# A change to a kernel

A Trainium2 kernel in raw Bass. Each change is traced through the code before it is run; then its result is given, and at the end why.

## The inputs

From the reference program:

~~~python
D_MODEL = 1024
BATCH = 1
SEQ = 256
DEPTH = 1
MIX_WIDTH = D_MODEL
PLE_DIM = 256
DA_WIDTH = MIX_WIDTH // 2
DA_HEADS = 4
DA_V_DIM = DA_WIDTH // DA_HEADS
DA_HEAD_DIM = DA_V_DIM // 2
ROT_DIM = DA_HEAD_DIM // 4
ROPE_THETA = 500000.0
Q_BLOCK = 128
HG_WIDTH = MIX_WIDTH - DA_WIDTH
HG_HEADS = 4
HG_KEY_DIM = HG_WIDTH // HG_HEADS
HG_VAL_DIM = HG_WIDTH // HG_HEADS
CHUNK = 64
D_FF = 2816
CONV_WIDTH = 3
EPS = 1e-6
IN_SPLIT_SIZES = (
    DA_HEADS * 2 * DA_HEAD_DIM,
    DA_HEADS * 2 * DA_HEAD_DIM,
    DA_HEADS * DA_V_DIM,
    HG_HEADS * HG_KEY_DIM,
    HG_HEADS * HG_KEY_DIM,
    HG_HEADS * HG_KEY_DIM,
    HG_HEADS * HG_VAL_DIM,
    HG_HEADS * HG_VAL_DIM,
)
IN_COLS = sum(IN_SPLIT_SIZES)
IN_SPLIT_POINTS = tuple(int(c) for c in np.cumsum(IN_SPLIT_SIZES)[:-1])
HEAD_DIM = 64
FOX_HEADS = 8
DSA_HEADS = 8
IDX_HEADS = 8
IDX_DIM = 32
TOPK_MAX = 256
ROPE_FRACTION = 4
N_SUBLAYERS = 3
NORM_EPS = 1e-6
FOX_WIDTH = FOX_HEADS * HEAD_DIM
def setup_inputs(seed=0):
    out = dict(first_inputs(seed))
    for name, value in second_inputs(seed + 1).items():
        if name != "x":
            out[name + "_2"] = value
    return out
def setup_inputs(seed=0):
    import zlib
    import numpy as np
    out = dict(_drawn_inputs(seed))
    spreads = {}
    factors = {'lam_q1': 8.0,
     'lam_k2': 2.871,
     'hg_lb_gamma': 3.599,
     'hg_norm_g': 2.838,
     'ffn_conv_b': 5.91,
     'norm_ple_g': 7.328,
     'ada_b_2': 3.561,
     'norm_g_2': 4.03,
     'fox_f_bias_2': 64.0,
     'fox_qk_g_2': 8.0,
     'dsa_qk_g_2': 8.0}
    for name, (base, spread) in spreads.items():
        noise = np.random.default_rng([zlib.crc32(name.encode()), seed]).standard_normal(out[name].shape)
        drawn = base * np.exp(spread * noise) if base else spread * noise
        out[name] = jnp.asarray(drawn.astype(out[name].dtype))
    for name, factor in factors.items():
        out[name] = (out[name] * factor).astype(out[name].dtype)
    return out
~~~

## The kernel

This version passes the check below. Parts that the changes do not touch are left out, as marked.

~~~python
from contextlib import ExitStack
import numpy as np
import concourse.bass as bass
from concourse import mybir
ALU = mybir.AluOpType
ACT = mybir.ActivationFunctionType
F32 = mybir.dt.float32
F32R = mybir.dt.float32r
I32 = mybir.dt.int32
AXX = mybir.AxisListType.X
P = 128
S = 256
TT = S // P
D = 1024
KT = D // P
FF = 2816
FSTEP = FF // 256
# ... lines 18 to 24 left out
THETA = 500000.0
IN1, OUT1, FFN1, PLE, PGATE = 0, 16, 20, 53, 54
FFN2, IN2, BRANCH, OUT2, FFN3, CHUNKS = 58, 91, 110, 114, 118, 151
# ... lines 28 to 52 left out
def constants():
# ... lines 54 to 59 left out
    for name, period, half in (("rotA", 64, 8), ("rotI", 32, 4)):
        for m in range(P):
            if m % period < half:
                part(name)[m + half, m] = -1.0
            elif m % period < 2 * half:
# ... lines 65 to 72 left out
    f_a = np.float32(THETA) ** (-np.arange(8, dtype=np.float32) / np.float32(8))
    f_i = np.float32(THETA) ** (-np.arange(0, 8, 2, dtype=np.float32) / np.float32(8))
    for m in range(P):
        if m % 64 < 16:
            part("freq")[m, 0] = f_a[m % 8]
# ... lines 78 to 80 left out
def two_blocks(nc, A, out):
    with ExitStack() as ctx:
# ... lines 83 to 87 left out
        def sem(name):
            if name not in sems:
                sems[name] = ctx.enter_context(nc.semaphore(name))
            return sems[name]
# ... lines 92 to 98 left out
        oh = sb("oh", [KT, S], F32R)
# ... lines 100 to 137 left out
        psW = psX[:, 0:3, :]
# ... lines 139 to 186 left out
        f_t, f_g, f_a = take(2, S), take(2, S), take(2, S)
# ... lines 188 to 213 left out
        def _(sp):
# ... lines 215 to 221 left out
            def rows2(b, w, r0):
                rows = slice(r0, r0 + 256) if isinstance(r0, int) else bass.ds(r0, 256)
                return [(kview(raw[b % 3], 2), w[rows, :].rearrange("(k p) n -> p k n", p=P))]
            def coldyn(b, w, c0):
                if isinstance(c0, int):
# ... lines 227 to 265 left out
                load(OUT1 + j, cols(OUT1 + j, A["w_out"][0], 256 * j))
            adaw = A["ada_w_2"][0].rearrange("(k p) n -> p k n", p=P)
            def ada_unit(u):
                if not (isinstance(u, int) and u == 0):
                    sp.wait_ge(sem("ada0_used"), u)
                c0 = 256 * u if isinstance(u, int) else bass.ds(256 * u, 256)
                src = adaw[:, :, 256 * u:256 * u + 256] if isinstance(u, int) else adaw[:, :, c0]
                sp.dma_start(kview(adar[0], KT), src).then_inc(sem("ada0_loaded"), 16)
            def ada_group(g, r):
                if r == 0:
                    sp.wait_ge(sem("ada0_used"), ADA_UNITS + g)
                elif not (isinstance(g, int) and g == 0):
                    sp.wait_ge(sem("ada1_used"), g)
                c0 = 256 * ADA_UNITS + 512 * g
                src = adaw[:, 4 * r:4 * r + 4, c0:c0 + 512] if isinstance(g, int) else adaw[:, 4 * r:4 * r + 4, bass.ds(c0, 512)]
                sp.dma_start(kview(adar[r], 4), src).then_inc(sem(f"ada{r}_loaded"), 16)
            def ffn(b, w1, w3, w2, ada):
                load(b, cols(b, w1, 0))
                load(b + 1, cols(b + 1, w3, 0))
                if ada:
                    ada(0, 0)
                def step(i):
                    for n, chunk in enumerate((coldyn(b + 2, w1, 256 * i + 256), coldyn(b + 3, w3, 256 * i + 256),
                                               rows2(b + 4, w2, 256 * i))):
                        load(b + 2 + n, chunk, i)
                        if ada:
                            ada(i, n + 1)
                if ada:
                    step(0)
                    step(1)
                with sp.Fori(2 if ada else 0, FSTEP - 2) as i:
                    step(i)
                step(FSTEP - 2)
# ... lines 299 to 305 stand in the diff
                    if n < 3:
# ... lines 307 to 315 stand in the diff
            ada_unit(9)
            for j in range(4):
                load(PGATE + j, cols(PGATE + j, A["w_ple_gate"][0], 256 * j))
                if j == 2:
# ... lines 320 to 328 stand in the diff
                if what == "misc":
# ... lines 330 to 335 stand in the diff
            for j in range(4):
                load(OUT2 + j, cols(OUT2 + j, A["w_out_2"][0], 256 * j))
            ffn(FFN3, *(A[f"ffn2_{w}_2"][0] for w in ("w1", "w3", "w2")), None)
            o_v = out[0].rearrange("(t p) d -> p t d", p=P)
            for t in range(TT):
                sp.wait_ge(sem("out_ready"), t + 1)
                sp.dma_start(o_v[:, t, :], xtok[:, t, :]).then_inc(sem("stored"), 16)
            sp.wait_ge(sem("stored"), 32)
        def raw_count(b, i=0):
            extra = sum(len(MISC[m]) - 1 for m in range(2) if b >= IN2 + 6 + m and (b - IN2 - 6 - m) % 3 == 0)
            return 16 * (b // 3 + 1 + extra) + 16 * i
        @block.scalar
        def _(act):
            a_ = nc.scalar
            def hi(b, i=0):
                if isinstance(i, int) and b + 3 * i >= CHUNKS:
                    return
                act.wait_ge(sem(f"raw{b % 3}"), raw_count(b, i))
                if b >= RING:
                    act.wait_ge(sem("wt_used"), b - 2 + 3 * i)
                a_.copy(whi[b % 3][:, :], raw[b % 3][:, :]).then_inc(sem("hi_ready"), 1)
            def norm(m, need, p, shift):
                act.wait_ge(sem("x_ready"), need)
                for half in range(2):
                    v = slice(4 * half, 4 * half + 4)
                    a_.activation(nb[:, v, :], xT[:, v, :], ACT.Square).then_inc(sem("sq_ready"), 1)
                act.wait_ge(sem("mean_ready"), m + 1)
                a_.activation(rootv[:, :], psS[:, 0:S], ACT.Sqrt, bias=eps).then_inc(sem("root_ready"), 1)
                if p is None:
                    return
                for k in range(KT):
                    act.wait_ge(sem("hs_ready"), KT * p + k + 1)
                    a_.activation(hh[:, k, :], nb[:, k, :], ACT.Identity,
# ... lines 369 to 371 left out
            a_.copy(xT[:, 4:8, :], accv[:, 4:8, :]).then_inc(sem("x_copy"), 1)
            hi(0)
            hi(1)
            norm(0, 2, 0, lambda k: zero)
            act.wait_ge(sem("p_tr"), 1)
            a_.copy(pTh[:, :, :], psW[:, 2, :].rearrange("p (k s) -> p k s", k=2)).then_inc(sem("p_hi"), 1)
# ... lines 378 to 383 left out
            a_.activation(condT, colB("c", 0, 8), ACT.Silu).then_inc(sem("act_set"), 1)
# ... lines 385 to 388 left out
            for j, (what, c0) in enumerate(IN1_COLS):
                hi(IN1 + j + 2)
                bank = psW[:, j % 3, :]
                half = (j % 2) * 2
                two = bank.rearrange("p (a s) -> p a s", a=2)
                act.wait_ge(sem("wt_used"), IN1 + j + 1)
# ... lines 395 to 400 left out
                elif what == "g":
                    a_.activation(gT[:, half:half + 2, :], two, ACT.Sigmoid).then_inc(sem("gsig_ready"), 1)
                elif what == "hv":
                    a_.copy(hvt[:, :, (j % 2) * 256:(j % 2) * 256 + 256], two).then_inc(sem("in1_read_act"), 1)
                elif what in ("dq", "dk"):
                    a_.copy((qT if what == "dq" else kT)[:, half:half + 2, :], two).then_inc(sem("in1_read_act"), 1)
                elif what == "dv":
                    a_.copy(dvt[:, :, (j % 2) * 256:(j % 2) * 256 + 256], two).then_inc(sem("in1_read_act"), 1)
# ... lines 409 to 412 left out
                a_.activation(lf[:, d, :], lf[:, d, :], ACT.Ln, bias=lb[:, d:d + 1],
                              scale=omlb[:, d:d + 1]).then_inc(sem("lf_ready"), 1)
            for n in range(len(LEVELS) + 1):
                act.wait_ge(sem("lev_diff"), n + 1)
                a_.activation(qk[n % 2], qk[n % 2], ACT.Exp).then_inc(sem("lev_exp"), 1)
            def head_norm(tag, src, step, o_ready, per_half):
                for half in range(2):
                    act.wait_ge(sem(o_ready), per_half * (half + 1))
                    a_.activation(hn_sq[:, 2 * half:2 * half + 2, :], src(half), ACT.Square).then_inc(sem(f"{tag}_sq"), 1)
                for half in range(2):
                    act.wait_ge(sem(f"{tag}_mean"), half + 1)
                    a_.activation(hn_rt[:, 2 * half:2 * half + 2, :], psA[:, half, :].rearrange("p (a s) -> p a s", a=2),
                                  ACT.Sqrt, bias=eps).then_inc(sem(f"{tag}_root"), 1)
                for half in range(2):
                    act.wait_ge(sem(f"{tag}_of"), half + 1)
                    at = step + 2 * half
                    a_.copy(oh[:, at:at + 2, :], hn_of[:, 2 * half:2 * half + 2, :]).then_inc(sem(f"{tag}_ohi"), 1)
            head_norm("hg", lambda h: psW[:, h, :].rearrange("p (a s) -> p a s", a=2), 4, "hg_o", 1)
            for n in range(8):
                h, qt = n // 2, n % 2
                act.wait_ge(sem("da_max"), n + 1)
                if n >= 2:
                    act.wait_ge(sem("da_pt"), n - 1)
                for m in range(2):
                    a_.activation(da_p[n % 2][:, m, :], psX[:, 2 * (n % 2) + m, 0:256], ACT.Exp,
                                  bias=da_s[:, 16 + 2 * n + m:17 + 2 * n + m], scale=0.125,
                                  accum_out=da_s[:, 32 + 2 * n + m:33 + 2 * n + m]).then_inc(sem("da_exp"), 1)
                act.wait_ge(sem("da_pt"), n + 1)
                if h >= 2:
                    act.wait_ge(sem("da_oh"), h - 1)
                a_.copy(da_w[h % 2][:, :, P * qt:P * qt + P],
                        psA[:, n % 2, 0:256].rearrange("p (k q) -> p k q", k=2)).then_inc(sem("da_wt"), 1)
# ... lines 445 to 483 stand in the diff
                hi(PGATE + j + 2)
                act.wait_ge(sem("wt_used"), PGATE + j + 1)
                if j >= 2:
                    act.wait_ge(sem("x_ready"), 8 + j - 1)
                a_.activation(f_s[:, j % 2, :], psW[:, j % 3, :], ACT.Sigmoid).then_inc(sem("pg_sig"), 1)
# ... lines 489 to 495 stand in the diff
                if n:
                    act.wait_ge(sem("in2_read_dve"), n)
                a_.activation(m_rt[:, 0:width], psS[:, 0:width], ACT.Sqrt, bias=eps).then_inc(sem("m_root"), 1)
            for j, (what, c0) in enumerate(IN2_COLS):
                hi(IN2 + j + 2)
                if 1 <= j <= 7:
                    head_rms(j - 1, 256 if j == 7 else 512)
                act.wait_ge(sem("wt_used"), IN2 + j + 1)
                bank = psW[:, j % 3, :]
                two = bank.rearrange("p (a s) -> p a s", a=2)
                if what in ("fq", "fk", "dq") or (what, c0) == ("misc", 0):
                    w = 256 if what == "misc" else 512
                    if j >= 1:
                        act.wait_ge(sem("m_mean"), j)
                    a_.activation(m_sq[:, 0:w], bank[:, 0:w], ACT.Square).then_inc(sem("m_sq"), 1)
                    if what == "misc":
                        a_.copy(ikT, bank[:, 256:512]).then_inc(sem("misc_act"), 1)
                elif what == "misc":
                        a_.copy(iwt, psA[:, 1, 0:16].rearrange("p (t c) -> p t c", t=2)).then_inc(sem("misc_act"), 1)
                        a_.copy(dvt2, psA[:, 1, 128:256].rearrange("p (t c) -> p t c", t=2)).then_inc(sem("misc_act"), 1)
                elif what == "iq":
                    a_.copy(iqT, two).then_inc(sem("in2_read_act"), 1)
                elif what == "fv":
                    a_.copy(fvt[:, :, c0 - 1024:c0 - 768], two).then_inc(sem("in2_read_act"), 1)
                elif what in ("ga", "gb"):
                    k = 2 * ((j - 11) % 4)
                    a_.activation((gaS if what == "ga" else gbS)[:, k:k + 2, :], two, ACT.Sigmoid).then_inc(sem("in2_read_act"), 1)
            act.wait_ge(sem("ff_x"), 1)
            a_.activation(lgs[1][0:8, :], lgs[0][0:8, :], ACT.Abs).then_inc(sem("ff_act"), 1)
            act.wait_ge(sem("ff_act"), 1)
            a_.activation(lgs[1][0:8, :], lgs[1][0:8, :], ACT.Exp, scale=-1.0).then_inc(sem("ff_act"), 1)
            act.wait_ge(sem("ff_act"), 2)
            a_.activation(lgs[1][0:8, :], lgs[1][0:8, :], ACT.Ln, bias=one[0:8, :]).then_inc(sem("ff_act"), 1)
            def softmax_heads(tag, base):
                for h in range(8):
                    for qt in range(2):
                        act.wait_ge(sem(f"{tag}_max"), 2 * h + qt + 1)
                        if h >= 2:
                            act.wait_ge(sem(f"{tag}_pt"), h - 1)
                        v = m_p[h % 2][:, 0:128] if qt == 0 else m_p[h % 2][:, 128:384]
                        c = 2 * h + qt
                        a_.activation(v, v, ACT.Exp, bias=m_s[:, 32 + c:33 + c], scale=1.0,
                                      accum_out=m_s[:, 64 + c:65 + c]).then_inc(sem(f"{tag}_exp"), 1)
                    act.wait_ge(sem(f"{tag}_pt"), h + 1)
                    if h >= 2:
                        act.wait_ge(sem(f"{tag}_pv"), h - 1)
                    a_.copy(m_w[h % 2], psA[:, h % 2, 0:384]).then_inc(sem(f"{tag}_wt"), 1)
                for c in range(2):
                    act.wait_ge(sem(f"{tag}_pv"), 4 * c + 4)
                    dst = slice(4 * base + 2 * c, 4 * base + 2 * c + 2)
                    a_.copy(oh[:, dst, :], psA[:, 2 + c, :].rearrange("p (a s) -> p a s", a=2)).then_inc(sem(f"{tag}_ohi"), 1)
            softmax_heads("fox", 0)
            scale_i = 32 ** -0.5
            for qt in range(2):
                act.wait_ge(sem("ix_dots"), qt + 1)
                if qt == 1:
                    act.wait_ge(sem("ix_sum"), 1)
                w = 2 * P * (qt + 1)
                a_.activation(reluv[:, 0:4 * w].rearrange("p (a b) -> p a b", a=4), psA[:, :, 0:w], ACT.Relu,
                              scale=scale_i).then_inc(sem("ix_relu"), 1)
            softmax_heads("dsa", 1)
            for c in range(2):
                hi(BRANCH + 2 * c + 2)
                hi(BRANCH + 2 * c + 3)
                for t in range(2):
                    act.wait_ge(sem("mg_ready"), 2 * c + t + 1)
                    k = 4 * c + 2 * t
                    a_.copy(hh[:, k:k + 2, :], mg).then_inc(sem("mg_hi"), 1)
            for j in range(4):
# ... lines 565 to 571 stand in the diff
            a_.copy(xtok[:, 1, :], psA[:, 2:4, :].rearrange("p a b -> p (a b)")).then_inc(sem("out_ready"), 1)
        @block.vector
        def _(dve):
            v_ = nc.vector
            chain = [0, 0, 0]
            def link(ins):
                chain[0] += 1
                ins.then_inc(sem("dve_link"), 1)
                dve.wait_ge(sem("dve_link"), chain[0] + chain[1] * chain[2])
            def lo(b, i=0):
                if isinstance(i, int) and b + 3 * i >= CHUNKS:
                    return
                dve.wait_ge(sem("hi_ready"), b + 1 + 3 * i)
                v_.tensor_tensor(wlo[b % 3][:, :], raw[b % 3][:, :], whi[b % 3][:, :].bitcast(F32),
                                 ALU.subtract).then_inc(sem("lo_ready"), 1)
            def norm(m, p, gain, shift):
                dve.wait_ge(sem("root_ready"), m + 1)
                link(v_.reciprocal(rstd[:, :], rootv[:, :]))
                def low(k):
                    dve.wait_ge(sem("hhi_ready"), KT * p + k + 1)
                    v_.scalar_tensor_tensor(hl[:, k, :], nb[:, k, :], shift(k), hh[:, k, :].bitcast(F32),
                                            ALU.add, ALU.subtract).then_inc(sem("hlo_ready"), 1)
                for k in range(KT):
                    dst, s = (nb, "hs_ready") if p is not None else (xT, "x_ready")
                    v_.scalar_tensor_tensor(dst[:, k, :], xT[:, k, :], gain(k), rstd[:, :],
                                            ALU.mult, ALU.mult).then_inc(sem(s), 1)
                    if p is not None and k:
                        low(k - 1)
                if p is not None:
                    low(KT - 1)
            v_.memset(ones1k[:, :], 1.0 / D)
            v_.memset(ones128[:, :], 1.0 / P)
            v_.memset(ones[:, :], 1.0)
# ... lines 605 to 617 left out
            lo(0)
            lo(1)
# ... lines 620 to 623 left out
            v_.tensor_tensor(pTl[:, :, :], psW[:, 2, :].rearrange("p (k s) -> p k s", k=2), pTh[:, :, :].bitcast(F32),
# ... lines 625 to 661 left out
            for j, (what, c0) in enumerate(IN1_COLS):
                lo(IN1 + j + 2)
                half = (j % 2) * 2
                two = psW[:, j % 3, :].rearrange("p (a s) -> p a s", a=2)
# ... lines 666 to 668 left out
                elif what == "hq":
                    dve.wait_ge(sem("wt_used"), IN1 + j + 1)
# ... lines 671 to 688 left out
            def diffs(n):
# ... lines 690 to 700 left out
                B = LEVELS[n - 1]
# ... lines 702 to 706 left out
                nb_ = P // B
                for r in range(1):
                    mf = f0[:, :, :, H:H + 1].broadcast_to([P, 8, nb_, H])
                    mb = b0[:, :, :, H:H + 1].broadcast_to([P, 8, nb_, H])
# ... lines 711 to 714 left out
            def scaled(n):
# ... lines 716 to 722 left out
                B = LEVELS[n - 1]
# ... lines 724 to 764 left out
            def head_norm(tag, src, gain, step, silu):
# ... lines 766 to 774 left out
                for half in range(2):
                    dve.wait_ge(sem(f"{tag}_ohi"), half + 1)
                    at = step + 2 * half
                    v_.tensor_tensor(ol[:, at:at + 2, :], hn_of[:, 2 * half:2 * half + 2, :], oh[:, at:at + 2, :].bitcast(F32),
                                     ALU.subtract).then_inc(sem(f"{tag}_olo"), 1)
            head_norm("hg", lambda h: psW[:, h, :].rearrange("p (a s) -> p a s", a=2), colA("hgnorm"), 4, True)
# ... lines 781 to 788 left out
            for n in range(4):
# ... lines 790 to 793 left out
                rotary(x, x, psW[:, n % 3, :].rearrange("p (a s) -> p a s", a=2), 0, 2,
# ... lines 795 to 809 left out
            for j in range(4):
                lo(OUT1 + j + 2)
                dve.wait_ge(sem("wt_used"), OUT1 + j + 1)
                x = xT[:, 2 * j:2 * j + 2, :]
                v_.tensor_tensor(x, x, psW[:, j % 3, :].rearrange("p (a s) -> p a s", a=2), ALU.add).then_inc(sem("x_ready"), 1)
            gatep = psW[:, 0, :].rearrange("p (a s) -> p a s", a=2)
            upp = psW[:, 1, :].rearrange("p (a s) -> p a s", a=2)
            def conv(f, nb_, i, first):
                dve.wait_ge(sem("wt_used"), nb_ + 1 + 3 * i)
                if first:
                    dve.wait_ge(sem("ge_ready"), FSTEP * f + i + first)
                for t in range(2):
                    def tap(j):
                        if isinstance(i, int):
                            return colsA[:, 22 * j + 2 * (i + first) + t:22 * j + 2 * (i + first) + t + 1]
                        return colsA[:, bass.ds(2 * i + (22 * j + 2 * first + t), 1)]
                    ft = f_t[:, t, :]
# ... lines 827 to 829 left out
                ins.then_inc(sem("conv_ready"), 1)
            def ada_unit(u):
                dve.wait_ge(sem("ada0_loaded"), 16 * u + 16)
                if isinstance(u, int) and u == 0:
# ... lines 834 to 841 left out
                                                      ALU.mult, ALU.add)
                    if k < KT - 1:
                        link(ins)
                ins.then_inc(sem("ada0_used"), 1)
            def ada_part(g, r):
                if r == 0:
                    dve.wait_ge(sem("ada0_loaded"), 16 * (g + ADA_UNITS) + 16)
                    dve.wait_ge(sem("ada_sum"), g + ADA_UNITS + 1)
                else:
                    dve.wait_ge(sem("ada1_loaded"), 16 * g + 16)
                    dve.wait_ge(sem("ada0_used"), g + ADA_UNITS + 1)
                w = kview(adar[r], 4)
                for k in range(4):
                    c = condT[:, 4 * r + k:4 * r + k + 1]
                    if r == 0 and k == 0:
                        ins = v_.tensor_scalar(adacc[:, :], w[:, k, :], c, None, ALU.mult)
                    else:
                        ins = v_.scalar_tensor_tensor(adacc[:, :], w[:, k, :], c, adacc[:, :], ALU.mult, ALU.add)
                    if k < 3:
                        link(ins)
                ins.then_inc(sem(f"ada{r}_used"), 1)
            def modulation(pieces, c0, c1):
                dve.wait_ge(sem("ada_sum"), pieces + 1)
                link(v_.tensor_tensor(modT[:, c0:c1], psS[:, 256 + c0:256 + c1], colB("ada_b", c0, c1 - c0), ALU.add))
            def hidden(f, nb_, i, first):
                dve.wait_ge(sem("wt_used"), nb_ + 1 + 3 * i)
                dve.wait_ge(sem("ge_ready"), FSTEP * f + 1 + i + first)
                if f > 0 or first:
                    dve.wait_ge(sem("flo_ready"), FSTEP * f + i + first)
                v_.tensor_tensor(f_a, f_g, upp, ALU.mult).then_inc(sem("actf_ready"), 1)
            def hidden_lo(f, i, first):
                dve.wait_ge(sem("fhi_ready"), FSTEP * f + 1 + i + first)
# ... lines 874 to 891 stand in the diff
                if f == 0:
# ... lines 893 to 898 stand in the diff
                with dve.Fori(0, FSTEP - 2) as i:
                    chain[2] = i
                    step(f, b, i)
                assert chain[0] - start == links, (chain[0] - start, links)
                chain[0], chain[1], chain[2] = start + links * (FSTEP - 2), 0, 0
                step(f, b, FSTEP - 2)
                if f == 1:
# ... lines 906 to 912 stand in the diff
                        x = xT[:, 4 * c:4 * c + 4, :]
                        v_.tensor_tensor(x, x, accv[:, 4 * c:4 * c + 4, :], ALU.add).then_inc(sem("x_ready"), 1)
                else:
                    for k in range(KT):
                        v_.scalar_tensor_tensor(xT[:, k, :], accv[:, k, :], gate(k), xT[:, k, :], ALU.mult,
                                                ALU.add).then_inc(sem("x_ready"), 1)
            norm(1, 1, lambda k: colA("norm_ffn", k), lambda k: zero)
            ffn(FFN1, 0, None)
            norm(2, 2, lambda k: colA("norm_ple", k), lambda k: zero)
            lo(PLE + 2)
            for j in range(4):
                lo(PGATE + j + 2)
                dve.wait_ge(sem("pg_sig"), j + 1)
                dve.wait_ge(sem("wt_used"), PLE + 1)
                v = slice(2 * j, 2 * j + 2)
                sg = f_s[:, j % 2, :].rearrange("p (a s) -> p a s", a=2)
                link(v_.tensor_tensor(sg, sg, accv[:, v, :], ALU.mult))
                v_.tensor_tensor(xT[:, v, :], xT[:, v, :], sg, ALU.add).then_inc(sem("x_ready"), 1)
                ada_unit(10 + j)
            dve.wait_ge(sem("root_ready"), 4)
            modulation(ADA_UNITS, 0, 2 * ADA_UNITS)
            norm(3, None, lambda k: colA("final", k), None)
            def gains(s):
                v_.scalar_tensor_tensor(gain2[:, 8 * s:8 * s + 8], modT[:, 24 * s + 8:24 * s + 16], 1.0,
                                        colB("norm_g", 8 * s, 8), ALU.add, ALU.mult)
                gate = modT[:, 24 * s + 16:24 * s + 24]
                link(v_.tensor_scalar(gate, gate, 1.0 if s == 1 else 0.5, None, ALU.mult))
            gains(0)
            norm(4, 3, lambda k: gain2[:, k:k + 1], lambda k: modT[:, k:k + 1])
            ffn(FFN2, 1, lambda k: modT[:, 16 + k:17 + k])
            gains(1)
            gains(2)
            norm(5, 4, lambda k: gain2[:, 8 + k:9 + k], lambda k: modT[:, 24 + k:25 + k])
            def normed(n):
# ... lines 947 to 953 left out
                v_.scalar_tensor_tensor(dst, psW[:, n % 3, 0:w], gain, m_rt[:, 0:w], ALU.mult, ALU.mult).then_inc(sem("in2_read_dve"), 1)
            for j, (what, c0) in enumerate(IN2_COLS):
                lo(IN2 + j + 2)
                if 1 <= j <= 7:
                    normed(j - 1)
                if (what, c0) == ("misc", 1):
                    dve.wait_ge(sem("wt_used"), IN2 + j + 1)
# ... lines 961 to 977 left out
            def softmax_heads(tag, bias0, bias1):
                for h in range(8):
# ... lines 980 to 982 left out
                    bank = psW[:, h % 3, :]
# ... lines 984 to 994 left out
            def out_lo(tag, base):
                for c in range(2):
                    dve.wait_ge(sem(f"{tag}_ohi"), c + 1)
                    dst = slice(4 * base + 2 * c, 4 * base + 2 * c + 2)
                    v_.tensor_tensor(ol[:, dst, :], psA[:, 2 + c, :].rearrange("p (a s) -> p a s", a=2),
                                     oh[:, dst, :].bitcast(F32), ALU.subtract).then_inc(sem(f"{tag}_olo"), 1)
# ... lines 1001 to 1028 left out
            for c in range(2):
                lo(BRANCH + 2 * c + 2)
                lo(BRANCH + 2 * c + 3)
                dve.wait_ge(sem("wt_used"), BRANCH + 2 * c + 2)
# ... lines 1033 to 1046 left out
            for j in range(4):
                lo(OUT2 + j + 2)
                dve.wait_ge(sem("wt_used"), OUT2 + j + 1)
                for t in range(2):
                    k = 2 * j + t
                    v_.scalar_tensor_tensor(xT[:, k, :], psW[:, j % 3, 256 * t:256 * t + 256], modT[:, 40 + k:41 + k],
                                            xT[:, k, :], ALU.mult, ALU.add).then_inc(sem("x_ready"), 1)
            norm(6, 5, lambda k: gain2[:, 16 + k:17 + k], lambda k: modT[:, 48 + k:49 + k])
            ffn(FFN3, 2, lambda k: modT[:, 64 + k:65 + k])
        @block.tensor
        def _(pe):
# ... lines 1058 to 1069 left out
            def gemm(b, bank, xh, xl, i=0, first=None, done="wt_used"):
                have(b, i)
                for t in range(2):
                    for k in range(KT):
                        if first is not None and t == 0:
                            pe.wait_ge(sem("hlo_ready"), KT * first + k + 1)
# ... lines 1076 to 1078 left out
            def gemm_tok(b, bank):
# ... lines 1080 to 1084 left out
                ins.then_inc(sem("wt_used"), 1)
# ... lines 1086 to 1103 left out
            for k in range(2):
                for t in range(TT):
                    ins = pe.transpose(psW[:, 2, 256 * k + P * t:256 * k + P * t + P], ptok[:, t, P * k:P * k + P], ident)
            ins.then_inc(sem("p_tr"), 1)
            for j, (what, c0) in enumerate(IN1_COLS):
                if j == 2:
                    pe.wait_ge(sem("p_lo"), 1)
                if j >= 3:
# ... lines 1112 to 1114 left out
                    elif r < 8:
# ... lines 1116 to 1118 left out
                if what in ("hv", "dv"):
                    gemm_tok(IN1 + j, psW[:, j % 3, :])
                else:
                    gemm(IN1 + j, psW[:, j % 3, :], hh, hl, first=0 if j == 0 else None)
# ... lines 1123 to 1137 left out
            for h in range(4):
                for t in range(TT):
                    ins = pe.matmul(psW[:, h // 2, 256 * (h % 2):256 * (h % 2) + 256], hvt[:, t, P * h:P * h + P],
# ... lines 1141 to 1150 left out
            for n in range(4):
# ... lines 1152 to 1154 left out
                pe.matmul(psW[:, n % 3, :], rotA, x, start=True, stop=True).then_inc(sem("rot1"), 1)
# ... lines 1156 to 1182 left out
                        ins = pe.matmul(psA[:, 2 + h // 2, 256 * (h % 2):256 * (h % 2) + 256], dvt[:, kt, P * h:P * h + P],
                                        da_w[h % 2][:, kt, :], start=(kt == 0 and h % 2 == 0), stop=(kt == 1), skip_group_check=True)
                    ins.then_inc(sem("da_oh"), 1)
            head_means("da")
            pe.wait_ge(sem("hg_olo"), 2)
            pe.wait_ge(sem("da_olo"), 2)
            for j in range(4):
                if j == 3:
                    pe.wait_ge(sem("x_ready"), 3)
                gemm(OUT1 + j, psW[:, j % 3, :], oh, ol)
            def down(b, i, f, first):
                have(b, i)
                pe.wait_ge(sem("flo_ready"), FSTEP * f + i + first)
                for o in range(KT):
                    for k in range(2):
                        ins = mm3(accv[:, o, :], (b, 2), lambda w: w[:, k, P * o:P * o + P], oh[:, k, :], ol[:, k, :], False, False)
                ins.then_inc(sem("wt_used"), 1)
            def ada_sums(sem_used, u, n):
                pe.wait_ge(sem(sem_used), (u if sem_used == "ada0_used" else u - ADA_UNITS) + 1)
                c0 = 256 + (2 * u if n == 2 else 4 * u - 2 * ADA_UNITS)
                for k in range(n):
                    dst = psS[:, c0 + k:c0 + k + 1] if isinstance(u, int) else psS[:, bass.ds(c0 + k, 1)]
                    ins = pe.matmul(dst, adacc[:, P * k:P * k + P], ones[:, 0:1], start=True, stop=True,
                                    skip_group_check=True)
                ins.then_inc(sem("ada_sum"), 1)
            def ffn(b, f, norm_m, p, acc_free):
                mean(norm_m)
                pe.wait_ge(sem(acc_free[0]), acc_free[1])
                pe.wait_ge(sem("small_set"), 1)
                for a in range(4):
                    pe.matmul(psA[:, a, :], zeros[:, :], zeros[:, 0:1].broadcast_to([P, 512]), start=True, stop=False, skip_group_check=True)
                gemm(b, psW[:, 0, :], hh, hl, first=p)
                gemm(b + 1, psW[:, 1, :], hh, hl)
# ... lines 1216 to 1232 stand in the diff
            pe.wait_ge(sem("x_ready"), 8)
            have(PLE)
            for o in range(KT):
                for k in range(2):
                    ins = mm3(accv[:, o, :], (PLE, 2), lambda w: w[:, k, P * o:P * o + P], pTh[:, k, :], pTl[:, k, :],
                              o % 2 == 0 and k == 0, k == 1)
            ins.then_inc(sem("wt_used"), 1)
            mean(2)
            for j in range(4):
                if j == 3:
                    pe.wait_ge(sem("pg_sig"), 1)
                gemm(PGATE + j, psW[:, j % 3, :], hh, hl, first=2 if j == 0 else None)
                if j:
                    ada_sums("ada0_used", 9 + j, 2)
            ada_sums("ada0_used", 13, 2)
            mean(3)
            ffn(FFN2, 1, 4, 3, ("x_ready", 12))
            mean(5)
            def head_mean(n):
                w = 256 if IN2_COLS[n][0] == "misc" else 512
                pe.wait_ge(sem("m_sq"), n + 1)
                if n:
                    pe.wait_ge(sem("m_root"), n)
                pe.matmul(psS[:, 0:w], mean64, m_sq[:, 0:w], start=True, stop=True).then_inc(sem("m_mean"), 1)
            for j, (what, c0) in enumerate(IN2_COLS):
                b = IN2 + j
                bank = psW[:, j % 3, :]
                if j >= 3:
                    r = j - 3
                    if r <= 6:
                        pe.wait_ge(sem("in2_read_dve"), r + 1)
                        if r == 6:
                            pe.wait_ge(sem("misc_act"), 1)
                    elif r > 7:
# ... lines 1267 to 1269 left out
                elif (what, c0) == ("misc", 1):
# ... lines 1271 to 1280 left out
                    ins.then_inc(sem("wt_used"), 1)
                else:
                    gemm(b, bank, hh, hl, first=4 if j == 0 else None)
# ... lines 1284 to 1296 left out
            def softmax_heads(tag, score, v_of, prev):
                def sc(h):
                    if h >= 3:
                        pe.wait_ge(sem(f"{tag}_max"), 2 * (h - 3) + 2)
                    score(h, psW[:, h % 3, :]).then_inc(sem(f"{tag}_sc"), 1)
# ... lines 1302 to 1359 left out
            for j in range(4):
# ... lines 1361 to 1364 left out
                for o in range(4):
                    for k in range(4):
                        ins = mm3(psA[:, 2 * br + o // 2, 256 * (o % 2):256 * (o % 2) + 256], (b, 4),
                                  lambda w: w[:, k, P * o:P * o + P], oh[:, 4 * br + k, :], ol[:, 4 * br + k, :],
                                  k == 0 and o % 2 == 0, k == 3)
                ins.then_inc(sem("wt_used"), 1)
            pe.wait_ge(sem("mg_lo"), 4)
            for j in range(4):
                if j == 3:
                    pe.wait_ge(sem("x_ready"), 30)
                gemm(OUT2 + j, psW[:, j % 3, :], hh, hl)
            ffn(FFN3, 2, 6, 5, ("mg_lo", 4))
# ... lines 1377 to 1402 left out
~~~

## The check

Each version is built for the chip and then run in the instruction-level simulator with its race detector on. The run must end, and the outputs must be finite and agree with the reference within bounds. A version can fail by a data race, a semaphore race, a deadlock, NaN or inf, wrong values, a read of memory that it has not written, or a refusal by the build. The simulator fills memory that was never written with NaN and refuses most reads of bytes that still belong to an earlier tile.

## Change 1, to the kernel above

~~~diff
--- before.py
+++ after.py
@@ -299,7 +299,7 @@
                 load(b + 32, rows2(b + 32, w2, 256 * (FSTEP - 1)))
             sp.wait_ge(sem("x_ready"), 3)
             def units(i, n):
-                if n == 2 and not (isinstance(i, int) and i < 2):
+                if n == 3 and not (isinstance(i, int) and i < 2):
                     ada_unit(i - 1)
             def groups(i, n):
                 if isinstance(i, int) and i == 0:
@@ -307,9 +307,8 @@
                         ada_unit(11 + n)
                     else:
                         ada_group(0, 0)
-                elif n == 2 and not (isinstance(i, int) and i == 1):
-                    ada_group(i - 1, 0)
-                    ada_group(i - 1, 1)
+                elif n >= 2 and not (isinstance(i, int) and i == 1):
+                    ada_group(i - 1, n - 2)
             ada_unit(0)
             ffn(FFN1, A["w_ffn_gate"][0], A["w_ffn_up"][0], A["w_ffn_down"][0], units)
             load(PLE, [(kview(raw[PLE % 3], 2), A["w_ple"][0].rearrange("(k p) n -> p k n", p=P))])
@@ -320,9 +319,8 @@
                     ada_unit(10)
             ada_group(0, 1)
             ffn(FFN2, *(A[f"ffn1_{w}_2"][0] for w in ("w1", "w3", "w2")), groups)
-            for g in (9, 10):
-                ada_group(g, 0)
-                ada_group(g, 1)
+            ada_group(9, 0)
+            ada_group(9, 1)
             wi = A["w_in_2"][0]
             for j, (what, c0) in enumerate(IN2_COLS):
                 n = IN2 + j
@@ -330,6 +328,9 @@
                     load(n, [(kview(raw[n % 3], KT)[:, :, at:at + w], chunk_src(wi, c, w)) for at, c, w in MISC[c0]])
                 else:
                     load(n, cols(n, wi, c0))
+                if j == 1:
+                    ada_group(10, 0)
+                    ada_group(10, 1)
             for j in range(4):
                 w = A["w_br_fox_2" if j % 2 == 0 else "w_br_dsa_2"][0]
                 load(BRANCH + j, [(kview(raw[(BRANCH + j) % 3], 4), chunk_src(w, 512 * (j // 2), 512))])
@@ -445,39 +446,38 @@
             head_norm("da", lambda h: psA[:, 2 + h, :].rearrange("p (a s) -> p a s", a=2), 0, "da_oh", 2)
             for j in range(4):
                 hi(OUT1 + j + 2)
-            def ffn(b, f, glu):
-                def gate(nb_, i, first):
-                    hi(nb_ + 2, i)
-                    if glu:
-                        act.wait_ge(sem("conv_ready"), FSTEP * f + 1 + i + first)
+            def ffn(b, f):
+                def gate(i):
+                    if f == 0:
+                        act.wait_ge(sem("conv_ready"), i + 1)
                     else:
-                        act.wait_ge(sem("wt_used"), nb_ + 1 + 3 * i)
-                    if f > 0 or first:
-                        act.wait_ge(sem("actf_ready"), FSTEP * f + i + first)
-                    if glu:
-                        a_.activation(f_g, f_t, ACT.Gelu).then_inc(sem("ge_ready"), 1)
-                    else:
-                        a_.activation(f_g, psW[:, 0, :].rearrange("p (a s) -> p a s", a=2), ACT.Silu).then_inc(sem("ge_ready"), 1)
-                def down(nb_, i, first):
-                    hi(nb_ + 2, i)
-                    act.wait_ge(sem("actf_ready"), FSTEP * f + 1 + i + first)
-                    act.wait_ge(sem("wt_used"), nb_ + 1 + 3 * i)
+                        act.wait_ge(sem("wt_used"), b + 3 * i + (1 if isinstance(i, int) and i == 0 else 0))
+                    a_.activation(f_g, f_t if f == 0 else psW[:, 0, :].rearrange("p (a s) -> p a s", a=2),
+                                  ACT.Gelu if f == 0 else ACT.Silu).then_inc(sem("ge_ready"), 1)
+                def hidden_hi(i):
+                    act.wait_ge(sem("actf_ready"), FSTEP * f + i + 1)
                     a_.copy(oh[:, 0:2, :], f_a).then_inc(sem("fhi_ready"), 1)
-                gate(b, 0, 0)
+                def step(i):
+                    hi(b + 5, i)
+                    act.wait_ge(sem("actf_ready"), FSTEP * f + i + 1)
+                    gate(i + 1)
+                    hi(b + 6, i)
+                    hi(b + 7, i)
+                    act.wait_ge(sem("wt_used"), b + 5 + 3 * i)
+                    hidden_hi(i + 1)
+                hi(b + 2)
+                if f:
+                    act.wait_ge(sem("actf_ready"), FSTEP * f)
+                gate(0)
                 hi(b + 3)
-                act.wait_ge(sem("actf_ready"), FSTEP * f + 1)
-                a_.copy(oh[:, 0:2, :], f_a).then_inc(sem("fhi_ready"), 1)
+                hi(b + 4)
+                hidden_hi(0)
                 with act.Fori(0, FSTEP - 2) as i:
-                    gate(b + 2, i, 1)
-                    hi(b + 5, i)
-                    down(b + 4, i, 1)
-                gate(b + 29, 0, 10)
-                hi(b + 32)
-                down(b + 31, 0, 10)
-                hi(b + 34)
+                    step(i)
+                step(FSTEP - 2)
             norm(1, 6, 1, lambda k: zero)
             a_.preload_act_table(ACT.Gelu)
-            ffn(FFN1, 0, True)
+            ffn(FFN1, 0)
             norm(2, 8, 2, lambda k: zero)
             hi(PLE + 2)
             for j in range(4):
@@ -489,7 +489,7 @@
             norm(3, 12, None, None)
             norm(4, 20, 3, lambda k: modT[:, k:k + 1])
             a_.preload_act_table(ACT.Silu)
-            ffn(FFN2, 1, False)
+            ffn(FFN2, 1)
             norm(5, 28, 4, lambda k: modT[:, 24 + k:25 + k])
             def head_rms(n, width, post=None):
                 act.wait_ge(sem("m_mean"), n + 1)
@@ -565,7 +565,7 @@
                 hi(OUT2 + j + 2)
             norm(6, 36, 5, lambda k: modT[:, 48 + k:49 + k])
             a_.preload_act_table(ACT.Silu)
-            ffn(FFN3, 2, False)
+            ffn(FFN3, 2)
             act.wait_ge(sem("out_tr"), 1)
             a_.copy(xtok[:, 0, :], psA[:, 0:2, :].rearrange("p a b -> p (a b)")).then_inc(sem("out_ready"), 1)
             act.wait_ge(sem("out_tr"), 2)
@@ -874,18 +874,18 @@
                 dve.wait_ge(sem("actf_ready"), FSTEP * f + 1 + i + first)
                 v_.tensor_tensor(ol[:, 0:2, :], f_a, oh[:, 0:2, :].bitcast(F32), ALU.subtract).then_inc(sem("flo_ready"), 1)
             def step(f, b, i):
-                lo(b + 4, i)
                 if f == 0:
                     conv(f, b + 2, i, 1)
+                lo(b + 5, i)
                 if f == 1:
                     ada_part(i, 0)
-                lo(b + 5, i)
                 hidden(f, b + 3, i, 1)
+                lo(b + 6, i)
                 if f == 0:
                     ada_unit(i)
                 if f == 1:
                     ada_part(i, 1)
-                lo(b + 6, i)
+                lo(b + 7, i)
                 hidden_lo(f, i, 1)
             def ffn(b, f, gate):
                 lo(b + 2)
@@ -893,6 +893,7 @@
                     conv(f, b, 0, 0)
                 lo(b + 3)
                 hidden(f, b + 1, 0, 0)
+                lo(b + 4)
                 hidden_lo(f, 0, 0)
                 links, start = [11, 6, 0][f], chain[0]
                 chain[1] = links
@@ -906,7 +907,6 @@
                     ada_part(10, 0)
                     ada_part(10, 1)
                     modulation(ADA_UNITS + ADA_GROUPS, 2 * ADA_UNITS, 72)
-                lo(b + 34)
                 dve.wait_ge(sem("wt_used"), b + 33)
                 if gate is None:
                     for c in range(2):
@@ -1216,17 +1216,22 @@
                 def step(i):
                     pe.wait_ge(sem("ge_ready" if f else "conv_ready"), FSTEP * f + i + 1)
                     gemm(b + 2, psW[:, 0, :], hh, hl, i)
+                    if not (isinstance(i, int) and i == 0):
+                        ada(i - 1)
                     pe.wait_ge(sem("actf_ready"), FSTEP * f + i + 1)
                     gemm(b + 3, psW[:, 1, :], hh, hl, i)
                     down(b + 4, i, f, 1)
+                def ada(i):
                     if f == 0:
                         ada_sums("ada0_used", i, 2)
                     if f == 1:
                         ada_sums("ada1_used", i + ADA_UNITS, 4)
-                with pe.Fori(0, FSTEP - 2) as i:
+                step(0)
+                with pe.Fori(1, FSTEP - 2) as i:
                     step(i)
                 step(FSTEP - 2)
                 down(b + 32, 0, f, 11)
+                ada(FSTEP - 2)
                 if f == 1:
                     ada_sums("ada1_used", 10 + ADA_UNITS, 4)
             ffn(FFN1, 0, 1, 1, ("da_of", 2))
~~~

### Trace

1. The diff, in order.
- SP `units`: `ada_unit(i-1)` moves from n=2 to n=3 (`adar[0]`, `ada0_loaded`).
- SP `groups`: `ada_group(i-1,0)` at n=2, `(i-1,1)` at n=3.
- SP after FFN2: group 9 stays, and group 10 moves behind `load(IN2+1)`.
- ACT `ffn`: rewritten order of `hi`, `gate` and the `oh` copy; the calls and `Gelu`/`Silu` choice follow `f`.
- DVE `step`: `conv` first, then `lo(b+5)`, `lo(b+6)`, `lo(b+7)`; `lo(b+4)` goes to the prologue and the trailing `lo(b+34)` goes away.
- PE `step`: the ada sums of trip i-1 come after `gemm(b+2, i)`; trip 0 is peeled; `ada(FSTEP-2)` follows the last `down`.

2. Which chunks does ACT split? Old: b+2, b+3, loop b+4..b+30, then b+31..b+34. New: b+2, b+3, b+4, loop i=0..8 b+5..b+31, step(9) b+32, b+33, b+34. The set and order are the same. DVE gives b+2, b+3, b+4, b+5..b+31, b+32..b+34, the same order, so `hi_ready` and `lo_ready` counts still name chunks. For FFN3 (b=118), step(9) has 124+27=151 and 125+27=152, both stopped by the `>= CHUNKS` guard; inside the loop the largest is 125+24=149. `raw_count(65,9)` is chunk 92, below IN2+6=97, so its missing extra is zero.

3. Are `whi`/`wlo` slots free? `hi(b+5,i)` waits `wt_used` b+3+3i (gemm of b+2+3i), `hi(b+6,i)` waits b+4+3i, and `hi(b+7,i)` waits b+5+3i (that trip's `down`). Each is the previous user of the slot. `lo` follows `hi_ready`.

4. ACT gate values. For f>0, `gate(0)` waits b+1, gemm b. `gate(i+1)` waits b+3+3i, which is gemm b+2+3i: i=0 gives b+3, i=4 gives b+15, i=9 gives b+30. Right each time. For f=0 it waits `conv_ready` i+2. Does it overwrite `f_g` too early? `act.wait_ge(sem("actf_ready"), FSTEP * f + i + 1)` stands before it, so hidden(i) has read. The first gate of f>0 waits `FSTEP * f`. PE overwrites bank 0 only after `ge_ready` or `conv_ready`, and bank 1 only after `actf_ready` i+1.

5. `oh[:, 0:2]` is overwritten in `hidden_hi(i+1)`. The wait `wt_used` b+5+3i is the `down` of chunk b+4+3i, the reader of block i. At i=9 it is b+32, `down(b+31)`. DVE writes `ol` only after `fhi_ready` i+2, behind that same wait. `f_a` is rewritten after `flo_ready` i+1, itself after `fhi_ready`. Closed.

6. Deadlock in the prologue? ACT: `hi(b+2)`, gate(0), `hi(b+3)` (wt b+1), `hi(b+4)` (wt b+2), `hidden_hi(0)` (actf 1). DVE: lo(b+2), conv(0) for f=0, lo(b+3), hidden(0) (wt b+2, ge 1), lo(b+4), hidden_lo(0). PE gemms b and b+1 need only earlier chunks. gate(0) on f=0 needs conv(0), which needs gemm b and lo(b+2), both available before it. Nothing circular.

7. A middle trip i=4 of f=1. PE gemm(b+14) needs `ge_ready` 16 (gate(4), ACT trip 3) and lo(b+14) (DVE trip 3). ACT trip 4: hi(b+17) on wt b+15, gate(5), hi(b+18) on wt b+16, hi(b+19) on wt b+17. DVE trip 4: lo(b+17), part(4,0), hidden(5) with wt b+16, lo(b+18), part(4,1), lo(b+19), hidden_lo(5). PE `down(b+16)` needs `flo_ready` 11+5=16, from DVE trip 3. hi(b+19) therefore does not depend on DVE trip 4's tail. The order advances.

8. Does the delayed sum block DVE? `ada_part(i,0)` waits `ada_sum` i+ADA_UNITS+1, needing group i-1's sum. PE issues that after gemm(b+2,i), before its wait on `actf_ready`. That sum needs `ada1_used` i, from DVE trip i-1; the gemm needs lo(b+2+3i), also trip i-1. So it closes, though DVE waits longer. For f=0, `ada_unit(i)` comes after hidden(i+1), whose wait `wt_used` b+4+3i already lies behind ada(i-1). The exact adacc wait in `ada_unit` is in left-out lines; the need for sum i-1 is met either way.

9. Sum coverage: step(0) emits none, trips 1..8 emit 0..7, step(9) emits 8, then `ada(FSTEP - 2)` emits 9, and f=1 adds 10. All once, in order. `ada_part(10,0)` needs sum 9, which PE gives after `down(b+32)`; that needs lo(b+32) and flo 11 of block, both in DVE step(9). No cycle. Operands such as `bass.ds(c0 + k, 1)` take i-1 as SP already does with `256 * u`. All matmuls still use `start=True` on their own `psS` columns.

10. SP order against DVE, reading the slot rule as a load of chunk c needing lo(c-3) (the body of `load` is left out). FFN2 trip i: load(b+3+3i) needs lo(b+3i), group(i-1,0) needs part(i-2,0), load(b+4+3i) needs lo(b+1+3i), group(i-1,1) needs part(i-2,1). All lie in DVE trip i-2 or earlier, while DVE trip i-1 consumes them in the order lo, part 0, lo, part 1, lo. First case i=2: group 1 is used in DVE step 1. Group 0 is loaded at n=3 of trip 0 and before the ffn.

11. The end of FFN2 is the suspicious place, since DVE step(9) now asks for lo(b+33)=IN2 before part(9,1), and lo(b+34)=IN2+1 before part(10,0). SP gives load(b+32), group(9,0), group(9,1) (needs `ada1_used` 9, DVE step 8), load(IN2), load(IN2+1), then group 10, needing part(9,0) and part(9,1). load(IN2+1) needs lo(b+31), from step 8. The `if j == 1` placement matches exactly. Had group 10 stayed in front, SP's need for part(9,*) would still have been met in step(9), so there is slack.

12. End of FFN1: SP gives load(b+32), load(PLE)=b+33, ada_unit(9), load(PGATE)=b+34. DVE step(9) consumes lo(b+32), lo(b+33), ada_unit(9), lo(b+34). Same order. Unit i-1 at n=3 needs lo(b+1+3i) from DVE trip i-2. Closed.

13. DVE links per trip are unchanged in number (6 for f=1, from 3+3), so the assertion and `chain` values hold; in f=0, conv and ada_unit keep their relative order. The Trainium skill (DVE page) says same-engine read-after-write needs a semaphore; no such pair gains adjacency, since `lo` touches only raw, whi and wlo, and each dependent accumulation remains linked.

14. Weighing: the riskiest access is the early `oh` overwrite in `hidden_hi`, closed by `act.wait_ge(sem("wt_used"), b + 5 + 3 * i)`; the riskiest ordering is the FFN2 tail, which agrees across SP, ACT, DVE and PE. No fault follows from the printed lines, so a pass is forecast; the left-out bodies of `load`, `have` and `conv` hold the remaining doubt.

Verdict before the run: it passes the check (chance of passing: 86 in 100).

### Result

The version passed the check.

## Why change 1 passed

A near version deadlocked:

~~~text
DeadlockException: Deadlock detected!
simulate(): machine quiescent with 41 timeline(s) still parked — deadlock:
  core 0 I-2234: parked on SemWait { wait: SyncWait { sync_type: semaphore, id: 119, ant_name: Some("hi_ready"), wait_mode: sem_ge_imm, wait_value: Some(92), wait_reg: None }, receive_overhead_ns: 7 }
  core 0 I-290: parked on SemWait { wait: SyncWait { sync_type: semaphore, id: 113, ant_name: Some("ada1_used"), wait_mode: sem_ge_imm, wait_value: Some(10), wait_reg: None }, receive_overhead_ns: 0 }
[cut]
~~~

From that version to this one:

~~~diff
--- before.py
+++ after.py
@@ -300,5 +300,5 @@
             sp.wait_ge(sem("x_ready"), 3)
             def units(i, n):
-                if n == 2 and not (isinstance(i, int) and i < 2):
+                if n == 3 and not (isinstance(i, int) and i < 2):
                     ada_unit(i - 1)
             def groups(i, n):
@@ -308,7 +308,6 @@
                     else:
                         ada_group(0, 0)
-                elif n == 2 and not (isinstance(i, int) and i == 1):
-                    ada_group(i - 1, 0)
-                    ada_group(i - 1, 1)
+                elif n >= 2 and not (isinstance(i, int) and i == 1):
+                    ada_group(i - 1, n - 2)
             ada_unit(0)
             ffn(FFN1, A["w_ffn_gate"][0], A["w_ffn_up"][0], A["w_ffn_down"][0], units)
@@ -321,7 +320,6 @@
             ada_group(0, 1)
             ffn(FFN2, *(A[f"ffn1_{w}_2"][0] for w in ("w1", "w3", "w2")), groups)
-            for g in (9, 10):
-                ada_group(g, 0)
-                ada_group(g, 1)
+            ada_group(9, 0)
+            ada_group(9, 1)
             wi = A["w_in_2"][0]
             for j, (what, c0) in enumerate(IN2_COLS):
@@ -331,4 +329,7 @@
                 else:
                     load(n, cols(n, wi, c0))
+                if j == 1:
+                    ada_group(10, 0)
+                    ada_group(10, 1)
             for j in range(4):
                 w = A["w_br_fox_2" if j % 2 == 0 else "w_br_dsa_2"][0]
~~~

The change moves DVE's `lo(b + 6, i)` ahead of `ada_part(i, 1)`. In FFN2 (b=58) the peeled `step(f, b, FSTEP - 2)` then runs `lo` on chunk 64+27=91, which is IN2, before `ada_part(9, 1)`. That `lo` waits `hi_ready` 92, so ACT must have split IN2 and SP must have loaded it. SP's `ada_group(10, 1)` waits `ada1_used` 10, which only `ada_part(9, 1)` supplies.

The near version ran `for g in (9, 10):` before any IN2 load. The cycle was: SP waits for part (9,1), DVE waits for the split of IN2, ACT waits for SP's load. The message prints both values, `hi_ready` 92 and `ada1_used` 10. It does not name engines. Likely these are DVE and SP: PE's own wait for `ada1_used` 10 stands behind `down(b + 32, 0, f, 11)`, whose `flo_ready` 22 has not come.

Here `if j == 1:` puts group 10 after the loads of IN2 and IN2+1, so DVE gets past `lo(IN2)` first. In the passing kernel before the change, `ada_part(i, 1)` stood before `lo(b + 6, i)`, so group 10 could come early. The rule comes from the code: each queue blocks at its first unmet wait, so a load that the consumer needs first must not stand behind a wait that only the consumer's later work meets.

The trace in hindsight. Step 11 picked the right place and listed the right order, but its last claim is false: "Had group 10 stayed in front, SP's need for part(9,*) would still have been met in step(9), so there is slack". Part (9,0) would be met, giving `ada_group(10, 0)`. Part (9,1) would not, because it follows `lo` of chunk 91, whose load would then stand behind `ada_group(10, 1)`. The near run shows that deadlock. The move is needed, not slack.

The other counts hold on recounting. Step 10 assumed the left-out body of `load`, and step 8 left the `adacc` wait in `ada_unit` open. The pass shows no fault there in the simulator; chip behaviour was not run.

To carry over. When a consumer's order is changed so that a chunk's `lo` precedes the release of a shared buffer, check the producer's peeled tail too: a load it issues behind a wait for that release must not be one the consumer needs first.
